# A change to a kernel

A Trainium2 kernel in Tile for eight cores. Each change is traced through the code before it is run; then its result is given, and at the end why.

## The inputs

From the reference program:

~~~python
D_MODEL = 1024
BATCH = 1
SEQ = 256
DEPTH = 2
GROUP_WIDTH = D_MODEL // 4
N_GROUPS = 5
MIX_WIDTH = N_GROUPS * GROUP_WIDTH
POOL_WINDOWS = (2, 4, 8, 16)
POOL_CH = GROUP_WIDTH // len(POOL_WINDOWS)
CONV_WIDTH = 31
SHORT_CONV_WIDTH = 3
DIFF_HEADS = 4
DIFF_HEAD_DIM = GROUP_WIDTH // (2 * DIFF_HEADS)
MEM_HEADS = 4
MEM_HEAD_DIM = GROUP_WIDTH // MEM_HEADS
N_MEM = 256
Q_BLOCK = 128
PEER_HEADS = 8
PEER_N_KEYS = 128
PEER_N_EXPERTS = PEER_N_KEYS * PEER_N_KEYS
PEER_TOPK = 16
PEER_QUERY_DIM = 256
PEER_HALF = PEER_QUERY_DIM // 2
PEER_CHUNK = 128
EPS = 1e-6
IN_COLS = 10 * GROUP_WIDTH
IN_SPLITS = (GROUP_WIDTH, 3 * GROUP_WIDTH, 6 * GROUP_WIDTH, 9 * GROUP_WIDTH)
kernel_name = 'hybrid_parallel_groups_peer_encoder'
_drawn_inputs = setup_float32
def setup_float32(seed: int = 0) -> dict:
    key = jax.random.key(0)
    ks = jax.random.split(key, 24)
    f32 = jnp.float32
    nrm = lambda k, shape, sc: jax.random.normal(k, shape, f32) * sc
    gain = lambda k, shape: 1.0 + 0.02 * jax.random.normal(k, shape, f32)
    L = DEPTH
    return {
        'x': nrm(ks[0], (BATCH, SEQ, D_MODEL), 1.0),
        'mem': nrm(ks[1], (BATCH, N_MEM, D_MODEL), 1.0),
        'norm_mix': gain(ks[2], (L, D_MODEL)),
        'w_in': nrm(ks[3], (L, D_MODEL, IN_COLS), D_MODEL ** -0.5),
        'pool_w': nrm(ks[4], (L, len(POOL_WINDOWS), POOL_CH, POOL_CH), POOL_CH ** -0.5),
        'pool_scale': 1.0 + 0.1 * jax.random.normal(ks[5], (L, GROUP_WIDTH), f32),
        'conv_dw': nrm(ks[6], (L, CONV_WIDTH, GROUP_WIDTH), CONV_WIDTH ** -0.5),
        'conv_ln_g': gain(ks[7], (L, GROUP_WIDTH)),
        'conv_ln_b': nrm(ks[8], (L, GROUP_WIDTH), 0.02),
        'conv_pw': nrm(ks[9], (L, GROUP_WIDTH, GROUP_WIDTH), GROUP_WIDTH ** -0.5),
        'diff_qk_norm': gain(ks[10], (L, 2, DIFF_HEAD_DIM)),
        'diff_lambda': nrm(ks[11], (L, 4, DIFF_HEAD_DIM), 0.1),
        'diff_subln': gain(ks[12], (L, 2 * DIFF_HEAD_DIM)),
        'sconv_w': nrm(ks[13], (L, SHORT_CONV_WIDTH, GROUP_WIDTH), SHORT_CONV_WIDTH ** -0.5),
        'mem_norm': gain(ks[14], (L, D_MODEL)),
        'w_mem_kv': nrm(ks[15], (L, D_MODEL, 2 * GROUP_WIDTH), D_MODEL ** -0.5),
        'mem_qk_norm': gain(ks[16], (L, 2, MEM_HEAD_DIM)),
        'group_norm': gain(ks[17], (L, MIX_WIDTH)),
        'w_out': nrm(ks[18], (L, MIX_WIDTH, D_MODEL), MIX_WIDTH ** -0.5),
        'norm_ffn': gain(ks[19], (L, D_MODEL)),
        'peer_wq': nrm(ks[20], (L, D_MODEL, PEER_HEADS * PEER_QUERY_DIM), D_MODEL ** -0.5),
        'peer_subkeys': nrm(ks[21], (L, PEER_HEADS, 2, PEER_N_KEYS, PEER_HALF), PEER_HALF ** -0.5),
        'peer_u': nrm(ks[22], (L, PEER_N_EXPERTS, D_MODEL), D_MODEL ** -0.5),
        'peer_v': nrm(ks[23], (L, PEER_N_EXPERTS, D_MODEL), 0.1),
    }
def setup_float32(seed=0):
    import zlib
    import numpy as np
    out = dict(_drawn_inputs(seed))
    spreads = {}
    factors = {'conv_ln_g': 4.754,
     'conv_ln_b': 5.908,
     'diff_qk_norm': 3.719,
     'diff_subln': 6.019,
     'mem_norm': 4.048,
     'mem_qk_norm': 4.144,
     'group_norm': 2.714,
     'norm_ffn': 7.435}
    for name, (base, spread) in spreads.items():
        noise = np.random.default_rng([zlib.crc32(name.encode()), seed]).standard_normal(out[name].shape)
        drawn = base * np.exp(spread * noise) if base else spread * noise
        out[name] = __import__('jax').numpy.asarray(drawn.astype(out[name].dtype))
    for name, factor in factors.items():
        out[name] = (out[name] * factor).astype(out[name].dtype)
    return out
def setup_inputs():
    return {k: jnp.asarray(v).astype(jnp.bfloat16) for k, v in setup_float32(0).items()}
~~~

## The kernel

This version passes the check below. Parts that the changes do not touch are left out, as marked.

~~~python
import math
import numpy as np
import ml_dtypes
import concourse.bass as bass
from concourse import mybir
ALU = mybir.AluOpType
AF = mybir.ActivationFunctionType
AX = mybir.AxisListType
f32 = mybir.dt.float32
bf = mybir.dt.bfloat16
i32 = mybir.dt.int32
u32 = mybir.dt.uint32
u16 = mybir.dt.uint16
G8 = [list(range(8))]
EPS = 1e-6
T = 16
def input_shard_spec():
    A = ("core_a", "core_b", "hbm")
    return {
        "peer_u": (None, A, None),
        "peer_v": (None, A, None),
        "peer_wq": (None, None, A),
# ... lines 23 to 28 left out
    }
def core_table():
    t = np.zeros((8, 128, 8), np.float32)
    for c in range(8):
# ... lines 33 to 41 left out
    return t
def pool_table():
    t = np.arange(256)
    out = np.zeros((4, 128, 2, 256), np.float32)
    for g, w in enumerate((2, 4, 8, 16)):
        lo = np.clip(t - w // 2, 0, 256)
        hi = np.clip(t + w // 2, 0, 256)
        m = ((t[:, None] >= lo[None]) & (t[:, None] < hi[None])) / (hi - lo)[None]
        m = m - np.eye(256)
        out[g] = m.reshape(2, 128, 256).transpose(1, 0, 2)
    return out.astype(ml_dtypes.bfloat16)
def block_ones(n, half):
    t = np.zeros((n, 2), np.float32)
    t[:half, 0] = 1
    t[half:, 1] = 1
    return t
DUMP = None
def kernel(tc, ins, outs):
    nc = tc.nc
    V, S, Pl, PE = nc.vector, nc.scalar, nc.gpsimd, nc.tensor
# ... lines 62 to 68 left out
    ):
        def dump(name, ap):
            if DUMP is not None:
                DUMP(nc, name, ap)
# ... lines 73 to 75 left out
        def pm(shape, dt=f32, name="mm"):
            return PM.tile(shape, dt, name=name, tag="mm")
        def pa(shape, dt=f32, name="acc"):
            return PA.tile(shape, dt, name=name, tag="acc")
        ld = nc.sync.dma_start
        identf = C.tile([128, 128], f32, name="identf")
        V.memset(identf[:], 1.0)
        Pl.affine_select(out=identf[:], in_=identf[:], pattern=[[-1, 128]], compare_op=ALU.is_equal,
                         fill=0.0, base=0, channel_multiplier=1)
        ident = C.tile([128, 128], bf, name="ident")
        V.tensor_copy(out=ident[:], in_=identf[:])
        onesf = C.tile([128, 128], f32, name="onesf")
        V.memset(onesf[:], 1.0)
        iot = C.tile([128, 128, T], bf, name="iot")
        Pl.iota(iot[:], [[1, 128], [0, T]], base=0, channel_multiplier=0, allow_small_or_imprecise_dtypes=True)
        xt = W.tile([128, 2, 1024], bf, name="xt", tag="big1")
        ld(out=xt[:], in_=ins["x"][0].rearrange("(c p) d -> p c d", p=128))
        cst = C.tile([128, 8], f32, name="cst")
        ld(out=cst[:], in_=nc.inline_tensor(core_table(), name="core_table")[bass.ds(pid, 1)].rearrange("c p k -> p (c k)"))
        band = C.tile([128, 2, 256], bf, name="band")
        blk64 = C.tile([128, 2], f32, name="blk64")
        V.tensor_copy(out=blk64[:, 0:1], in_=cst[:, 7:8])
        V.tensor_scalar(out=blk64[:, 1:2], in0=cst[:, 7:8], scalar1=-1.0, scalar2=1.0, op0=ALU.mult, op1=ALU.add)
        blk32 = C.tile([64, 2], f32, name="blk32")
# ... lines 100 to 102 left out
        def load_mix(l):
            w = {}
            w_in = ins["w_in"][l].rearrange("(k p) n -> p k n", p=128)
            wA = C.tile([128, 8, 160], bf, name=f"wA{l}", tag="w_wA")
            wB = C.tile([128, 8, 320], bf, name=f"wB{l}", tag="w_wB")
# ... lines 108 to 117 left out
            prm = C.tile([40, 128], bf, name=f"prm{l}", tag="w_prm")
# ... lines 119 to 141 left out
            pc = C.tile([128, 40], f32, name=f"pc{l}")
            V.tensor_copy(out=pc[:], in_=pp[:])
            w["pc"] = pc
            G = C.tile([128, 4], f32, name=f"G{l}")
# ... lines 146 to 148 left out
            cw = C.tile([34, 32], bf, name=f"cw{l}", tag="w_cw")
# ... lines 150 to 153 left out
            taps = C.tile([32, 34], f32, name=f"taps{l}")
            V.tensor_copy(out=taps[:], in_=cp[:])
            diag = C.tile([32, 31, 32], bf, name=f"diag{l}", tag="w_diag")
# ... lines 157 to 159 left out
            pw = C.tile([64, 32], bf, name=f"plw{l}", tag="w_plw")
            ld(out=pw[:], in_=ins["pool_w"][l, bass.ds(hd, 1), :, bass.ds(sd * 32, 32)].rearrange("g c d -> (g c) d"))
            w["plw"] = pw
            cpw = C.tile([128, 2, 256], bf, name=f"cpw{l}", tag="w_cpw")
            lg(out=cpw[:], in_=ins["conv_pw"][l].rearrange("(j p) d -> p j d", p=128))
            w["cpw"] = cpw
            lp = C.tile([128, 4, 32], bf, name=f"lp{l}", tag="w_lp")
            lg(out=lp[:], in_=ins["diff_lambda"][l:l + 1].partition_broadcast(128).rearrange("p o a b -> p (o a) b"))
            lm = C.tile([128, 2, 32], f32, name=f"lm{l}", tag="w_lm")
            V.tensor_tensor(out=lm[:], in0=lp[:, 0::2, :], in1=lp[:, 1::2, :], op=ALU.mult)
            ls = C.tile([128, 4], f32, name=f"ls{l}")
# ... lines 171 to 173 left out
            lam = C.tile([128, 1], f32, name=f"lam{l}")
            V.scalar_tensor_tensor(out=lam[:], in0=ls[:, 2:3], scalar=li, in1=ls[:, 3:4], op0=ALU.add, op1=ALU.subtract)
            w["lam"], w["li"] = lam, li
            sl = C.tile([128, 1], f32, name=f"sl{l}")
# ... lines 178 to 180 left out
            sg = C.tile([128, 2], f32, name=f"sg{l}")
# ... lines 182 to 185 left out
            woA = C.tile([128, 4, 2, 128], bf, name=f"woA{l}", tag="w_woA")
            woP = C.tile([64, 8, 2, 128], bf, name=f"woP{l}", tag="w_woP")
            woC = C.tile([128, 2, 128], bf, name=f"woC{l}", tag="w_woC")
# ... lines 189 to 197 left out
        def load_mem(l, w):
            wk = C.tile([128, 8, 128], bf, name=f"wkv{l}", tag="w_wkv")
            src = ins["w_mem_kv"][l].rearrange("(k p) n -> p k n", p=128)
            ld(out=wk[:, :, 0:64], in_=src[:, :, bass.ds(hd * 64, 64)])
            ld(out=wk[:, :, 64:128], in_=src[:, :, bass.ds(hd * 64 + 256, 64)])
            wh = C.tile([128, 2, 8, 128], bf, name=f"wkh{l}", tag="w_wkh")
            for k in range(8):
                g = w["pc"][:, 32 + k:33 + k]
                V.tensor_scalar(out=wh[:, 0, k], in0=wk[:, k], scalar1=g, scalar2=None, op0=ALU.mult)
                V.scalar_tensor_tensor(out=wh[:, 1, k], in0=wk[:, k], scalar=g, in1=wh[:, 0, k], op0=ALU.mult, op1=ALU.subtract)
            w["wkv"] = wh
        def load_route(l, w):
            wq = C.tile([128, 8, 256], bf, name=f"wq{l}")
            lg = nc.gpsimd.dma_start if l == 0 else ld
            lg(out=wq[:], in_=ins["peer_wq"][l].rearrange("(k p) n -> p k n", p=128))
            sk = C.tile([128, 2, 128], bf, name=f"sk{l}")
            lg(out=sk[:], in_=ins["peer_subkeys"][l, 0].rearrange("j k c -> k j c"))
            sp = pm([128, 2, 128], bf)
            for j in range(2):
                PE.transpose(sp[:, j], sk[:, j], ident[:])
            skT = C.tile([128, 2, 128], f32, name=f"skT{l}")
            S.copy(out=skT[:], in_=sp[:])
            w["wq"], w["skT"] = wq, skT
        uT = C.tile([128, 8, 2048], bf, name="uT")
        def load_u(l):
            for q in range(4):
                nc.sync.dma_start_transpose(out=uT[:, :, q * 512:(q + 1) * 512], in_=ins["peer_u"][l, q * 512:(q + 1) * 512, :])
        vt = C.tile([128, 16, 1024], bf, name="vt")
        def load_v(l, q0, q1, gate):
            v = ins["peer_v"][l].rearrange("(e p) d -> p e d", p=128)
            for q in range(q0, q1):
                V.tensor_copy(out=vt[0:1, 2 * q, 0:1], in_=gate)
                ld(out=vt[:, 2 * q:2 * q + 2], in_=v[:, 2 * q:2 * q + 2])
        def rsqrt(dst, src, shape, tag, iters=2):
            y = D.tile(shape, f32, name=tag + "y", tag=tag + "y")
            t = D.tile(shape, f32, name=tag + "t", tag=tag + "t")
            V.tensor_scalar(out=y[:].bitcast(i32), in0=src.bitcast(i32), scalar1=-0.5, scalar2=1597463007.0,
                            op0=ALU.mult, op1=ALU.add)
            for i in range(iters):
                V.scalar_tensor_tensor(out=t[:], in0=y[:], scalar=-0.5, in1=y[:], op0=ALU.mult, op1=ALU.mult)
                V.tensor_tensor(out=t[:], in0=t[:], in1=src, op=ALU.mult)
                V.scalar_tensor_tensor(out=(dst if i == iters - 1 else y[:]), in0=t[:], scalar=1.5, in1=y[:],
                                       op0=ALU.add, op1=ALU.mult)
        def rcol_of(ss, tag):
            r = D.tile([128, 2], f32, name=tag + "r", tag=tag + "r")
            rsqrt(r[:], ss, [128, 2], tag + "q")
            return r
        def rrow_of(r, tag, dt):
            dg = D.tile([128, 2, 128], f32, name="dg", tag="dg")
            ps = pm([128, 2, 128])
            for c in range(2):
                V.tensor_scalar(out=dg[:, c], in0=identf[:], scalar1=r[:, c:c + 1], scalar2=None, op0=ALU.mult)
                PE.matmul(ps[:, c], lhsT=onesf[:], rhs=dg[:, c], start=True, stop=True)
            row = D.tile([128, 256], dt, name=tag + "row", tag=tag + "row")
            S.copy(out=row[:], in_=ps[:].rearrange("p c t -> p (c t)"))
            return row
        w0 = load_mix(0)
        ld(out=band[:], in_=nc.inline_tensor(pool_table(), name="pool_table")[bass.ds(hd, 1)].rearrange("g p c t -> p (g c) t"))
        mt = W.tile([128, 2, 1024], bf, name="mt", tag="big2")
        nc.scalar.dma_start(out=mt[:], in_=ins["mem"][0].rearrange("(c p) d -> p c d", p=128))
        xs0 = W.tile([128, 2, 128], bf, name="xs0")
# ... lines 259 to 261 left out
        ss0 = C.tile([128, 4], f32, name="ss0")
        junk = W.tile([128, 1024], bf, name="junk", tag="oa")
        for c in range(2):
            S.activation(out=junk[:], in_=xt[:, c], func=AF.Square, scale=1.0 / 32, accum_out=ss0[:, c:c + 1])
        V.tensor_scalar(out=ss0[:, 0:2], in0=ss0[:, 0:2], scalar1=EPS, scalar2=None, op0=ALU.add)
        xall = D.tile([128, 8, 516], bf, name="xall", tag="xall")
# ... lines 268 to 278 left out
        xres = C.tile([128, 2, 128], f32, name="xres")
        V.tensor_copy(out=xres[:], in_=xs0[:])
        for c in range(2):
            S.activation(out=junk[:], in_=mt[:, c], func=AF.Square, scale=1.0 / 32, accum_out=ss0[:, 2 + c:3 + c])
        V.tensor_scalar(out=ss0[:, 2:4], in0=ss0[:, 2:4], scalar1=EPS, scalar2=None, op0=ALU.add)
        memT = C.tile([128, 8, 256], bf, name="memT")
# ... lines 285 to 291 left out
        rm = C.tile([128, 2], f32, name="rmem")
        V.tensor_copy(out=rm[:], in_=rmem[:])
        bias = C.tile([128, 256], f32, name="bias")
        Pl.iota(bias[:], [[-1, 256]], base=0, channel_multiplier=1, allow_small_or_imprecise_dtypes=True)
        V.tensor_scalar(out=bias[:], in0=bias[:], scalar1=cst[:, 0:1], scalar2=None, op0=ALU.add)
        S.activation(out=bias[:], in_=bias[:], func=AF.Abs)
        V.tensor_scalar(out=bias[:], in0=bias[:], scalar1=cst[:, 1:2], scalar2=None, op0=ALU.mult)
        kT = C.tile([128, 256], f32, name="kT")
        hpad = C.tile([32, 286], bf, name="hpad")
        V.memset(hpad[:], 0.0)
        spad = C.tile([32, 258], f32, name="spad")
        V.memset(spad[:], 0.0)
        def mem_kv(l, w):
            ps = pm([128, 2, 128])
            for c in range(2):
                for q in range(2):
                    for k in range(8):
                        PE.matmul(ps[:, c], lhsT=memT[:, k, c * 128:(c + 1) * 128], rhs=w["wkv"][:, q, k], start=(k + q == 0), stop=(k + q == 8))
            kv = C.tile([128, 2, 128], bf, name=f"kvm{l}", tag="w_kvm")
            kf = D.tile([128, 2, 64], f32, name="kvf", tag="kvf")
            for c in range(2):
                S.activation(out=kv[:, c, 64:128], in_=ps[:, c, 64:128], func=AF.Copy, scale=rm[:, c:c + 1])
                S.activation(out=kf[:, c], in_=ps[:, c, 0:64], func=AF.Copy, scale=rm[:, c:c + 1])
            sq = D.tile([128, 2, 64], f32, name="kvsq", tag="kvsq")
            V.tensor_tensor(out=sq[:], in0=kf[:], in1=kf[:], op=ALU.mult)
            st = D.tile([128, 2], f32, name="kvst", tag="kvst")
            V.tensor_reduce(out=st[:], in_=sq[:], axis=AX.X, op=ALU.add)
            V.tensor_scalar(out=st[:], in0=st[:], scalar1=1.0 / 64, scalar2=EPS, op0=ALU.mult, op1=ALU.add)
            rs = D.tile([128, 2], f32, name="kvrs", tag="kvrs")
            rsqrt(rs[:], st[:], [128, 2], "kvq")
            kn = C.tile([128, 2, 128], f32, name=f"kn{l}")
            V.memset(kn[:], 0.0)
            for c in range(2):
                V.tensor_scalar(out=kn[:, c, 64:128], in0=kf[:, c], scalar1=rs[:, c:c + 1], scalar2=None, op0=ALU.mult)
            w["kvm"] = kv
            tkm = pm([128, 2, 128])
            for c in range(2):
                PE.transpose(tkm[:, c], kn[:, c], identf[:])
            kmt = C.tile([128, 256], f32, name=f"kmt{l}", tag="w_kmt")
            S.copy(out=kmt[64:128], in_=tkm[64:128].rearrange("p c t -> p (c t)"))
            w["kmt"] = kmt
        mem_kv(0, w0)
        def mixer(l, w, xall, ssv, W):
# ... lines 335 to 350 left out
            rq = W.tile([128, 2], f32, name="rq")
            V.tensor_tensor(out=rq[:], in0=r[:], in1=cst[:, 2:4], op=ALU.mult)
            qk = W.tile([128, 256], f32, name="qk")
            qo = W.tile([128, 128], f32, name="qo")
            kvp = W.tile([128, 2, 128], bf, name="kvp")
            for c in range(2):
                S.activation(out=qk[:, 128 + 64 * c:192 + 64 * c], in_=psB[c][:, 128:192], func=AF.Copy, scale=r[:, c:c + 1])
            V.tensor_scalar(out=qo[:], in0=psB[0][:, 0:128], scalar1=rq[:, 0:1], scalar2=None, op0=ALU.mult)
            V.scalar_tensor_tensor(out=qk[:, 0:128], in0=psB[1][:, 0:128], scalar=rq[:, 1:2], in1=qo[:], op0=ALU.mult, op1=ALU.add)
            sq = W.tile([128, 8, 32], f32, name="sqk")
            V.tensor_tensor(out=sq[:].rearrange("p a b -> p (a b)"), in0=qk[:], in1=qk[:], op=ALU.mult)
            s8 = W.tile([128, 8], f32, name="s8")
            V.tensor_reduce(out=s8[:], in_=sq[:], axis=AX.X, op=ALU.add)
            mq = W.tile([128, 1], f32, name="mq")
            V.tensor_tensor(out=mq[:], in0=s8[:, 2:3], in1=s8[:, 3:4], op=ALU.add)
            V.tensor_scalar(out=s8[:, 2:4], in0=mq[:].broadcast_to([128, 2]), scalar1=0.5, scalar2=None, op0=ALU.mult)
            V.tensor_scalar(out=s8[:], in0=s8[:], scalar1=1.0 / 32, scalar2=EPS, op0=ALU.mult, op1=ALU.add)
            r8 = W.tile([128, 8], f32, name="r8")
            rsqrt(r8[:], s8[:], [128, 8], "r8")
            qkn = W.tile([128, 256], f32, name="qkn")
            V.tensor_tensor(out=qkn[:].rearrange("p (a b) -> p a b", b=32), in0=qk[:].rearrange("p (a b) -> p a b", b=32),
                            in1=r8[:].unsqueeze(2).broadcast_to([128, 8, 32]), op=ALU.mult)
            for c in range(2):
                S.activation(out=kvp[:, c], in_=psB[c][:, 192:320], func=AF.Copy, scale=r[:, c:c + 1])
            pA = W.tile([128, 256], f32, name="pA")
            V.tensor_tensor(out=pA[:], in0=psA[:], in1=rrow[:], op=ALU.mult)
            th = W.tile([32, 256], f32, name="th")
            S.activation(out=th[:], in_=pA[32:64], func=AF.Tanh, scale=0.5)
            t2 = W.tile([32, 256], f32, name="t2")
            V.scalar_tensor_tensor(out=t2[:], in0=th[:], scalar=1.0, in1=pA[0:32], op0=ALU.add, op1=ALU.mult)
            V.tensor_scalar(out=hpad[:, 15:271], in0=t2[:], scalar1=0.5, scalar2=None, op0=ALU.mult)
            cps = pm([128, 2, 32])
            for c in range(2):
                for k in range(31):
                    PE.matmul(cps[:, c], lhsT=hpad[:, c * 128 + k:c * 128 + k + 128], rhs=w["diag"][:, k], start=(k == 0), stop=(k == 30))
            cg = W.tile([32, 256], f32, name="cg")
            S.copy(out=cg[:], in_=pA[96:128])
            hh = W.tile([32, 256], f32, name="hh")
            S.copy(out=hh[:], in_=pA[64:96])
            bg = W.tile([32, 256], f32, name="bg")
            V.tensor_tensor(out=bg[:], in0=psG[:], in1=rrow[0:32], op=ALU.mult)
            pp = pm([64, 256])
            for c in range(2):
                PE.matmul(pp[:], lhsT=kvp[:, c, 64:128], rhs=band[:, c], start=(c == 0), stop=(c == 1))
            pl = W.tile([64, 256], bf, name="pl")
            S.copy(out=pl[:], in_=pp[:])
            py = pm([32, 256])
            PE.matmul(py[:], lhsT=w["plw"][:], rhs=pl[:], start=True, stop=True)
            csn = D.tile([128, 72], bf, name="csn", tag="csn")
            S.copy(out=csn[:, 0:64], in_=cps[:].rearrange("p c k -> p (c k)"))
            psn = D.tile([64, 256], bf, name="psn", tag="psn")
            psq = W.tile([64, 256], f32, name="psq")
            S.activation(out=psn[0:32], in_=py[:], func=AF.Copy, scale=w["sg"][0:32, 1:2])
            S.activation(out=psq[0:32], in_=py[:], func=AF.Square, scale=w["pc"][0:32, 21:22])
            Pl.tensor_tensor(out=spad[:, 1:257], in0=hh[:], in1=cg[:], op=ALU.mult)
            sa = W.tile([32, 256], f32, name="sa")
            tp = w["taps"]
            V.tensor_scalar(out=sa[:], in0=spad[:, 0:256], scalar1=tp[:, 31:32], scalar2=None, op0=ALU.mult)
            for i in (1, 2):
                V.scalar_tensor_tensor(out=sa[:], in0=spad[:, i:i + 256], scalar=tp[:, 31 + i:32 + i], in1=sa[:], op0=ALU.mult, op1=ALU.add)
            V.tensor_tensor(out=psq[32:64], in0=sa[:], in1=bg[:], op=ALU.mult)
            S.activation(out=psn[32:64], in_=psq[32:64], func=AF.Copy, scale=w["pc"][32:64, 1:2])
            Pl.tensor_tensor(out=psq[32:64], in0=psq[32:64], in1=psq[32:64], op=ALU.mult)
            tq = pa([128, 128])
            PE.transpose(tq[:], qkn[:, 0:128], identf[:])
            tk = pa([64, 2, 128])
            for c in range(2):
                PE.transpose(tk[:, c], qkn[:, 128 + 64 * c:192 + 64 * c], identf[:])
            S.copy(out=kT[64:128], in_=w["kmt"][64:128])
            S.copy(out=kT[0:64], in_=tk[:].rearrange("p c t -> p (c t)"))
            qz = W.tile([128, 3, 128], f32, name="qz")
            for j in (2, 0, 1):
                V.tensor_scalar(out=qz[:, j], in0=tq[:], scalar1=w["G"][:, j:j + 1], scalar2=None, op0=ALU.mult)
            scm = pa([128, 256])
            PE.matmul(scm[:], lhsT=qz[:, 2], rhs=kT[:], start=True, stop=True)
            sc = pa([128, 2, 256])
            for j in range(2):
                PE.matmul(sc[:, j], lhsT=qz[:, j], rhs=kT[:], start=True, stop=True)
            nm = W.tile([128, 3], f32, name="nm")
            z = W.tile([128, 3], f32, name="z")
            pr = W.tile([128, 3, 256], bf, name="pr")
            rz = W.tile([128, 4], f32, name="rz")
            sb = W.tile([128, 2, 256], f32, name="sb")
            V.tensor_reduce(out=nm[:, 2:3], in_=scm[:], axis=AX.X, op=ALU.max, negate=True)
            S.activation(out=pr[:, 2], in_=scm[:], func=AF.Exp, bias=nm[:, 2:3], accum_out=z[:, 2:3])
            for j in range(2):
                V.tensor_tensor(out=sb[:, j], in0=sc[:, j], in1=bias[:], op=ALU.add)
                V.tensor_reduce(out=nm[:, j:j + 1], in_=sb[:, j], axis=AX.X, op=ALU.max, negate=True)
                S.activation(out=pr[:, j], in_=sb[:, j], func=AF.Exp, bias=nm[:, j:j + 1], accum_out=z[:, j:j + 1])
            pst = pm([128, 2, 2])
            for c in range(2):
                PE.matmul(pst[:, c], lhsT=psq[:, c * 128:(c + 1) * 128], rhs=blk32[:], start=True, stop=True)
            V.tensor_copy(out=csn[:, 64:72].bitcast(f32), in_=pst[:].rearrange("p c g -> p (c g)"))
            crv = D.tile([128, 8, 72], bf, name="crv", tag="crv")
            prv = D.tile([64, 8, 256], bf, name="prv", tag="grv")
            with tc.collective(replica_groups=G8, shared_outs=[crv[:], prv[:]], sems=1) as cc:
                n = cc.remote_dma_broadcast_einops(crv[:].bitcast(u16), csn[:].bitcast(u16), remote_sem=cc.sems[0], repeat="R p f -> S p R f")
                n += cc.remote_dma_broadcast_einops(prv[:], psn[:], remote_sem=cc.sems[0], repeat="R p f -> S p R f")
                cc.wait_inc(cc.sems[0], n, acquire=[crv[:], prv[:]])
            load_v(l, 0, 2, crv[0:1, 0, 0:1])
            V.reciprocal(out=rz[:, 0:3], in_=z[:])
            V.tensor_tensor(out=rz[:, 3:4], in0=rz[:, 1:2], in1=w["lam"][:], op=ALU.mult)
            p1 = W.tile([128, 256], f32, name="p1")
            V.tensor_scalar(out=p1[:], in0=pr[:, 1], scalar1=rz[:, 3:4], scalar2=None, op0=ALU.mult)
            aa = W.tile([128, 256], bf, name="aa")
            V.scalar_tensor_tensor(out=aa[:], in0=pr[:, 0], scalar=rz[:, 0:1], in1=p1[:], op0=ALU.mult, op1=ALU.subtract)
            at = pa([128, 4, 128], bf)
            for c in range(2):
                PE.transpose(at[:, 2 + c], pr[:, 2, c * 128:(c + 1) * 128], ident[:])
            for c in range(2):
                PE.transpose(at[:, c], aa[:, c * 128:(c + 1) * 128], ident[:])
            aT = W.tile([128, 4, 128], bf, name="aT")
            S.copy(out=aT[:, 2:4], in_=at[:, 2:4])
            V.tensor_copy(out=aT[:, 0:2], in_=at[:, 0:2])
            ov = pa([128, 128])
            for c in range(2):
                PE.matmul(ov[:, 0:64], lhsT=aT[:, c], rhs=kvp[:, c, 0:64], start=(c == 0), stop=(c == 1))
            ovm = pa([128, 64])
            for c in range(2):
                PE.matmul(ovm[:], lhsT=aT[:, 2 + c], rhs=w["kvm"][:, c, 64:128], start=(c == 0), stop=(c == 1))
            osq = W.tile([128, 64], f32, name="osq")
            od = W.tile([128, 2], f32, name="od")
            S.activation(out=osq[:], in_=ov[:, 0:64], func=AF.Square, accum_out=od[:, 0:1])
            on = W.tile([128, 128], f32, name="on")
            S.activation(out=on[:, 64:128], in_=ovm[:], func=AF.Copy, scale=rz[:, 2:3])
            V.tensor_scalar(out=od[:, 0:1], in0=od[:, 0:1], scalar1=1.0 / 64, scalar2=EPS, op0=ALU.mult, op1=ALU.add)
            rsqrt(od[:, 1:2], od[:, 0:1], [128, 1], "od")
            V.tensor_scalar(out=on[:, 0:64], in0=ov[:, 0:64], scalar1=od[:, 1:2], scalar2=None, op0=ALU.mult)
            ot = pa([128, 128])
            PE.transpose(ot[:], on[:], identf[:])
            asn = D.tile([128, 132], bf, name="asn", tag="asn")
            asq = W.tile([128, 128], f32, name="asq")
            S.activation(out=asq[:], in_=ot[:], func=AF.Square, scale=w["sl"][:])
            V.tensor_scalar(out=asn[:, 0:128], in0=ot[:], scalar1=w["sg"][:, 0:1], scalar2=None, op0=ALU.mult)
            ast = pa([128, 2])
            PE.matmul(ast[:], lhsT=asq[:], rhs=blk64[:], start=True, stop=True)
            V.tensor_scalar(out=asn[:, 128:132].bitcast(f32), in0=ast[:], scalar1=1.0 / 256, scalar2=EPS / 4, op0=ALU.mult, op1=ALU.add)
            hc = W.tile([128, 2, 8, 32], f32, name="hc")
            mv = W.tile([128, 2, 2], f32, name="mv")
            bs = W.tile([128, 2, 6], f32, name="bs")
            for c in range(2):
                V.tensor_copy(out=hc[:, c], in_=crv[:, :, c * 32:(c + 1) * 32])
                V.bn_stats(out=bs[:, c], in_=hc[:, c].rearrange("p r k -> p (r k)"))
                V.bn_aggr(out=mv[:, c], in_=bs[:, c])
            ve = W.tile([128, 2], f32, name="ve")
            V.tensor_scalar(out=ve[:], in0=mv[:, :, 1], scalar1=EPS, scalar2=None, op0=ALU.add)
            rv = W.tile([128, 2], f32, name="rv")
            rsqrt(rv[:], ve[:], [128, 2], "lnq")
            hn = W.tile([128, 2, 256], bf, name="hn")
            for c in range(2):
                V.tensor_scalar(out=hn[:, c], in0=hc[:, c].rearrange("p r k -> p (r k)"), scalar1=mv[:, c, 0:1], scalar2=rv[:, c:c + 1], op0=ALU.subtract, op1=ALU.mult)
            hT = pm([128, 2, 2, 128], bf)
            for j in range(2):
                for c in range(2):
                    PE.transpose(hT[:, j, c], hn[:, c, j * 128:(j + 1) * 128], ident[:])
            si = W.tile([128, 2, 256], bf, name="si")
            zz = W.tile([128, 2, 256], f32, name="zz")
            tz = W.tile([128, 2, 256], f32, name="tz")
            for j in range(2):
                S.activation(out=zz[:, j], in_=hT[:, j].rearrange("p c t -> p (c t)"), func=AF.Identity, scale=w["pc"][:, 14 + j:15 + j],
                             bias=w["pc"][:, 16 + j:17 + j])
                S.activation(out=tz[:, j], in_=zz[:, j], func=AF.Tanh, scale=0.5)
            V.tensor_scalar(out=tz[:], in0=tz[:], scalar1=0.5, scalar2=0.5, op0=ALU.mult, op1=ALU.add)
            V.tensor_tensor(out=si[:], in0=tz[:], in1=zz[:], op=ALU.mult)
            gs = W.tile([128, 2, 3], f32, name="gs")
            yct = pm([128, 2, 256])
            for c in range(2):
                for j in range(2):
                    PE.matmul(yct[:, c], lhsT=si[:, j, c * 128:(c + 1) * 128], rhs=w["cpw"][:, j], start=(j == 0), stop=(j == 1))
            yj = W.tile([128, 256], f32, name="yj")
            for c in range(2):
                S.activation(out=yj[:], in_=yct[:, c], func=AF.Square, accum_out=gs[:, c, 2:3])
            ycs = pm([128, 2, 256])
            for m in range(2):
                for j in range(2):
                    PE.matmul(ycs[:, m], lhsT=w["cpw"][:, j, m * 128:(m + 1) * 128], rhs=si[:, j], start=(j == 0), stop=(j == 1))
            yc = W.tile([128, 2, 256], bf, name="yc")
            for m in range(2):
                S.activation(out=yc[:, m], in_=ycs[:, m], func=AF.Copy, scale=w["pc"][:, 12 + m:13 + m])
            V.tensor_reduce(out=gs[:, :, 0:2], in_=crv[:, :, 64:72].bitcast(f32).rearrange("p r (c g) -> p c g r", c=2), axis=AX.X, op=ALU.add)
            gm = W.tile([128, 6], f32, name="gm")
            V.tensor_scalar(out=gm[:], in0=gs[:].rearrange("p c g -> p (c g)"), scalar1=1.0 / 256, scalar2=EPS, op0=ALU.mult, op1=ALU.add)
            gr = W.tile([128, 2, 3], f32, name="gr")
            rsqrt(gr[:].rearrange("p c g -> p (c g)"), gm[:], [128, 6], "gr")
            for c in range(2):
                pg = pm([128, 3, 128])
                for R in range(8):
                    PE.matmul(pg[:, 0:2].rearrange("p g d -> p (g d)"), lhsT=prv[:, R, c * 128:(c + 1) * 128],
                              rhs=w["woP"][:, R].rearrange("p g d -> p (g d)"), start=(R == 0), stop=(R == 7))
                for j in range(2):
                    PE.matmul(pg[:, 2], lhsT=yc[:, j, c * 128:(c + 1) * 128], rhs=w["woC"][:, j], start=(j == 0), stop=(j == 1))
                for g in range(3):
                    V.scalar_tensor_tensor(out=xres[:, c], in0=pg[:, g], scalar=gr[:, c, g:g + 1], in1=xres[:, c], op0=ALU.mult, op1=ALU.add)
            arv = D.tile([128, 8, 132], bf, name="arv", tag="arv")
            with tc.collective(replica_groups=G8, shared_outs=[arv[:]], sems=1) as cc:
                n = cc.remote_dma_broadcast_einops(arv[:].bitcast(u16), asn[:].bitcast(u16), remote_sem=cc.sems[0], repeat="R p f -> S p R f")
                cc.wait_inc(cc.sems[0], n, acquire=[arv[:]])
            ga = W.tile([128, 2, 2], f32, name="ga")
            V.tensor_reduce(out=ga[:], in_=arv[:, :, 128:132].bitcast(f32).rearrange("p (h s) g -> p s g h", s=2), axis=AX.X, op=ALU.add)
            gb = W.tile([128, 2, 2], f32, name="gb")
            rsqrt(gb[:].rearrange("p c g -> p (c g)"), ga[:].rearrange("p c g -> p (c g)"), [128, 4], "ga")
            for c in range(2):
                pt = pa([128, 2, 128])
                for h in range(4):
                    PE.matmul(pt[:].rearrange("p g d -> p (g d)"), lhsT=arv[:, 2 * h + c, 0:128],
                              rhs=w["woA"][:, h].rearrange("p g d -> p (g d)"), start=(h == 0), stop=(h == 3))
                for g in range(2):
                    V.scalar_tensor_tensor(out=xres[:, c], in0=pt[:, g], scalar=gb[:, c, g:g + 1], in1=xres[:, c], op0=ALU.mult, op1=ALU.add)
            load_v(l, 2, 4, arv[0:1, 0, 0:1])
        def gather_x(gcol):
            xs = D.tile([128, 516], bf, name="xsn", tag="xsn")
            ps = pm([128, 2, 128])
            for c in range(2):
                PE.transpose(ps[:, c], xres[:, c], identf[:])
            pf = ps[:].rearrange("p c t -> p (c t)")
            S.activation(out=xs[:, 0:256], in_=pf, func=AF.Copy, scale=gcol)
            V.scalar_tensor_tensor(out=xs[:, 256:512], in0=pf, scalar=gcol, in1=xs[:, 0:256], op0=ALU.mult, op1=ALU.subtract)
            sj = D.tile([128, 128], f32, name="sj", tag="sj")
            s2 = D.tile([128, 2], f32, name="s2", tag="s2")
            for c in range(2):
                S.activation(out=sj[:], in_=xres[:, c], func=AF.Square, accum_out=s2[:, c:c + 1])
            V.tensor_scalar(out=xs[:, 512:516].bitcast(f32), in0=s2[:], scalar1=1.0 / 1024, scalar2=EPS / 8, op0=ALU.mult, op1=ALU.add)
            xa = D.tile([128, 8, 516], bf, name="xall", tag="xall")
            with tc.collective(replica_groups=G8, shared_outs=[xa[:]], sems=1) as cc:
                n = cc.remote_dma_broadcast_einops(xa[:].bitcast(u16), xs[:].bitcast(u16), remote_sem=cc.sems[0], repeat="R p f -> S p R f")
                cc.wait_inc(cc.sems[0], n, acquire=[xa[:]])
            ssv = D.tile([128, 2], f32, name="ssv", tag="ssv")
            V.tensor_reduce(out=ssv[:], in_=xa[:, :, 512:516].bitcast(f32).rearrange("p r c -> p c r"), axis=AX.X, op=ALU.add)
            return xa, ssv
        def ffn(l, w, xa, ssv, W):
            load_v(l, 4, 8, xa[0:1, 0, 0:1])
            r = rcol_of(ssv, "ff")
            qT = W.tile([128, 2, 256], f32, name="qT")
            for j in range(2):
                ps = pm([128, 256])
                for q in range(2):
                    for k in range(8):
                        PE.matmul(ps[:], lhsT=w["wq"][:, k, j * 128:(j + 1) * 128], rhs=xa[:, k, 256 * q:256 * q + 256], start=(k + q == 0), stop=(k + q == 8))
                (V.tensor_copy if j else S.copy)(out=qT[:, j], in_=ps[:])
                if j == 0:
                    rrow = rrow_of(r, "ff", bf)
            xn = W.tile([128, 8, 256], bf, name="xn")
            V.tensor_tensor(out=xn[:], in0=xa[:, :, 0:256], in1=rrow[:].unsqueeze(1).broadcast_to([128, 8, 256]), op=ALU.mult)
            scs = []
            for c in range(2):
                sc = pm([128, 2, 128])
                for j in range(2):
                    PE.matmul(sc[:, j], lhsT=qT[:, j, c * 128:(c + 1) * 128], rhs=w["skT"][:, j], start=True, stop=True)
                scs.append(sc)
            act = W.tile([128, 16, 256], bf, name="act")
            def umm(e2):
                ps = pa([128, 2, 256])
                for i in range(2):
                    e = 2 * e2 + i
                    for k in range(8):
                        PE.matmul(ps[:, i], lhsT=uT[:, k, e * 128:(e + 1) * 128], rhs=xn[:, k], start=(k == 0), stop=(k == 7))
                S.activation(out=act[:, 2 * e2:2 * e2 + 2], in_=ps[:], func=AF.Gelu)
            def topk(c):
                sc = scs[c]
                v1 = D.tile([128, 2, 16], f32, name="v1", tag=f"v1{c}")
                x1 = D.tile([128, 2, 16], u32, name="x1", tag=f"x1{c}")
                for j in range(2):
                    mr = D.tile([128, 128], f32, name="mr", tag=f"mr{j}")
# ... lines 614 to 618 left out
                cand = D.tile([128, 16, 16], f32, name="cand", tag="cand")
                V.tensor_tensor(out=cand[:], in0=v1[:, 0].unsqueeze(2).broadcast_to([128, 16, 16]),
                                in1=v1[:, 1].unsqueeze(1).broadcast_to([128, 16, 16]), op=ALU.add)
                best = D.tile([128, 16], f32, name="best", tag=f"best{c}")
                ci = D.tile([128, 16], u32, name="ci", tag=f"ci{c}")
                cv = cand[:].rearrange("p a b -> p (a b)")
                m2 = D.tile([128, 256], f32, name="m2", tag="m2")
# ... lines 626 to 630 left out
                rt = D.tile([128, 3, 16], bf, name="rt", tag=f"rt{c}")
                ex = D.tile([128, 16], f32, name="ex", tag=f"ex{c}")
                zz = D.tile([128, 2], f32, name="zg", tag=f"zg{c}")
                V.tensor_scalar(out=ex[:], in0=best[:], scalar1=best[:, 0:1], scalar2=r[:, c:c + 1], op0=ALU.subtract, op1=ALU.mult)
                S.activation(out=ex[:], in_=ex[:], func=AF.Exp, accum_out=zz[:, 0:1])
                ab = D.tile([128, 2, 16], u32, name="ab", tag=f"ab{c}")
                V.tensor_single_scalar(out=ab[:, 0], in_=ci[:], scalar=4, op=ALU.logical_shift_right)
                V.tensor_single_scalar(out=ab[:, 1], in_=ci[:], scalar=15, op=ALU.bitwise_and)
                abf = D.tile([128, 2, 16], bf, name="abf", tag=f"abf{c}")
                V.tensor_copy(out=abf[:], in_=ab[:])
                x1f = D.tile([128, 2, 16], bf, name="x1f", tag=f"x1f{c}")
                V.tensor_copy(out=x1f[:], in_=x1[:])
                E1 = D.tile([128, 2, 16, 16], bf, name="E1", tag="E1")
# ... lines 644 to 650 left out
                rrv = D.tile([16, 3, 8, 16], bf, name="rrv", tag=f"rrv{c}")
                with tc.collective(replica_groups=G8, shared_outs=[rrv[:]], sems=1) as cc:
                    n = cc.remote_dma_broadcast_einops(rrv[:], rt[:], remote_sem=cc.sems[0], rearrange="R (S p) f k -> S p f R k")
                    cc.wait_inc(cc.sems[0], n, acquire=[rrv[:]])
                return rrv
            H = W.tile([128, 16, 2, 128], bf, name="H")
            def slots(c, rrv):
                tr = pm([128, 3, T], bf)
                for i in range(3):
                    PE.transpose(tr[:, i], rrv[:, i].rearrange("p r k -> p (r k)"), ident[0:16, 0:16])
                sl = D.tile([128, 3, T], bf, name="slots", tag=f"slots{c}")
                S.copy(out=sl[:], in_=tr[:])
                oa = W.tile([128, 128, T], bf, name="oa", tag=f"oa{c}")
                ob = W.tile([128, 128, T], bf, name="ob", tag=f"ob{c}")
                V.tensor_tensor(out=oa[:], in0=iot[:], in1=sl[:, 0].unsqueeze(1).broadcast_to([128, 128, T]), op=ALU.is_equal)
                V.tensor_tensor(out=oa[:], in0=oa[:], in1=sl[:, 2].unsqueeze(1).broadcast_to([128, 128, T]), op=ALU.mult)
                V.tensor_tensor(out=ob[:], in0=iot[:], in1=sl[:, 1].unsqueeze(1).broadcast_to([128, 128, T]), op=ALU.is_equal)
                return oa, ob
            def gmat(c, o):
                oa, ob = o
                gsn = D.tile([128, 8, 16, T], bf, name="gsn", tag="gsn")
                for q in range(4):
                    ps = pm([128, 4, 128])
                    for t in range(4):
                        PE.matmul(ps[:, t], lhsT=ob[:, :, 4 * q + t], rhs=oa[:, :, 4 * q + t], start=True, stop=True)
                    (V.tensor_copy if q % 2 else S.copy)(
                        out=gsn[:, :, :, 4 * q:4 * q + 4].rearrange("p s i t -> p t (s i)"), in_=ps[:])
                grv = D.tile([128, 8, 16, T], bf, name="grv", tag="grv")
                with tc.collective(replica_groups=G8, shared_outs=[grv[:]], sems=1) as cc:
                    n = cc.remote_dma_broadcast_einops(grv[:].rearrange("p r i t -> p r (i t)"), gsn[:].rearrange("p s i t -> p s (i t)"), remote_sem=cc.sems[0], rearrange="R p S f -> S p R f")
                    cc.wait_inc(cc.sems[0], n, acquire=[grv[:]])
                V.tensor_tensor(out=H[:, :, c].rearrange("p i (r t) -> p i r t", t=T), in0=act[:, :, c * 128:(c + 1) * 128].rearrange("p i (r t) -> p i r t", t=T),
                                in1=grv[:].rearrange("p r i t -> p i r t"), op=ALU.mult)
            for e2 in range(5):
                umm(e2)
# ... lines 686 to 695 left out
            vsn = D.tile([128, 8, 2, 128], bf, name="vsn", tag="gsn")
            for c in range(2):
                for q in range(2):
                    ps = pa([128, 512])
                    for e in range(16):
                        PE.matmul(ps[:], lhsT=H[:, e, c], rhs=vt[:, e, q * 512:(q + 1) * 512], start=(e == 0), stop=(e == 15))
                    (V.tensor_copy if q else S.copy)(out=vsn[:, 4 * q:4 * q + 4, c, :], in_=ps[:].rearrange("p (s d) -> p s d", d=128))
            frv = D.tile([128, 8, 256], bf, name="frv", tag="frv")
            with tc.collective(replica_groups=G8, shared_outs=[frv[:]], sems=1) as cc:
                n = cc.remote_dma_broadcast_einops(frv[:], vsn[:].rearrange("p s c d -> p s (c d)"), remote_sem=cc.sems[0], rearrange="R p S f -> S p R f")
                cc.wait_inc(cc.sems[0], n, acquire=[frv[:]])
            ps = pm([128, 256])
            for R in range(8):
                PE.matmul(ps[:], lhsT=ident[:], rhs=frv[:, R], start=(R == 0), stop=(R == 7))
            V.tensor_tensor(out=xres[:], in0=ps[:].rearrange("p (c d) -> p c d", c=2), in1=xres[:], op=ALU.add)
        load_u(0)
        def mixer_(*a):
            with tc.sbuf_pool(name="mixw", bufs=1) as P_:
                mixer(*a, P_)
        def ffn_(*a):
            with tc.sbuf_pool(name="ffnw", bufs=1) as P_:
                ffn(*a, P_)
        mixer_(0, w0, xall, ss0[:, 0:2])
        xa, ssv = gather_x(w0["pc"][:, 30:31])
        w1 = load_mix(1)
        load_mem(1, w1)
        load_route(1, w1)
        mem_kv(1, w1)
        ffn_(0, w0, xa, ssv)
        xa, ssv = gather_x(w0["pc"][:, 31:32])
        mixer_(1, w1, xa, ssv[:])
        xa, ssv = gather_x(w1["pc"][:, 30:31])
        ffn_(1, w1, xa, ssv)
        xo = D.tile([128, 256], bf, name="xo", tag="xo")
        V.tensor_copy(out=xo[:], in_=xres[:].rearrange("p c d -> p (c d)"))
        xf = D.tile([128, 8, 256], bf, name="xf", tag="frv")
        with tc.collective(replica_groups=G8, shared_outs=[xf[:]], sems=1) as cc:
            n = cc.remote_dma_broadcast_einops(xf[:], xo[:], remote_sem=cc.sems[0], repeat="R p f -> S p R f")
            cc.wait_inc(cc.sems[0], n, acquire=[xf[:]])
        for c in range(2):
            ld(out=out[0, c * 128:(c + 1) * 128, :].rearrange("p (r d) -> p r d", r=8), in_=xf[:, :, c * 128:(c + 1) * 128])
~~~

## The check

Each version is built for the chip and then run in the instruction-level simulator with its race detector on. The run must end, and the outputs must be finite and agree with the reference within bounds. A version can fail by a data race, a semaphore race, a deadlock, NaN or inf, wrong values, a read of memory that it has not written, or a refusal by the build. The simulator fills memory that was never written with NaN and refuses most reads of bytes that still belong to an earlier tile. Tile gives a tile its slot at its first write; tiles of one tag take their slots in the order in which the code first writes them, while other ready work may be reordered; a deadlock over slots is found when the kernel is built.

## Change 1, to the kernel above

~~~diff
--- before.py
+++ after.py
@@ -411,6 +411,16 @@
             V.tensor_tensor(out=psq[32:64], in0=sa[:], in1=bg[:], op=ALU.mult)
             S.activation(out=psn[32:64], in_=psq[32:64], func=AF.Copy, scale=w["pc"][32:64, 1:2])
             Pl.tensor_tensor(out=psq[32:64], in0=psq[32:64], in1=psq[32:64], op=ALU.mult)
+            pst = pm([128, 2, 2])
+            for c in range(2):
+                PE.matmul(pst[:, c], lhsT=psq[:, c * 128:(c + 1) * 128], rhs=blk32[:], start=True, stop=True)
+            V.tensor_copy(out=csn[:, 64:72].bitcast(f32), in_=pst[:].rearrange("p c g -> p (c g)"))
+            crv = D.tile([128, 8, 72], bf, name="crv", tag="crv")
+            prv = D.tile([64, 8, 256], bf, name="prv", tag="grv")
+            with tc.collective(replica_groups=G8, shared_outs=[crv[:], prv[:]], sems=1) as cc:
+                n = cc.remote_dma_broadcast_einops(crv[:].bitcast(u16), csn[:].bitcast(u16), remote_sem=cc.sems[0], repeat="R p f -> S p R f")
+                n += cc.remote_dma_broadcast_einops(prv[:], psn[:], remote_sem=cc.sems[0], repeat="R p f -> S p R f")
+                cc.wait_inc(cc.sems[0], n, acquire=[crv[:], prv[:]])
             tq = pa([128, 128])
             PE.transpose(tq[:], qkn[:, 0:128], identf[:])
             tk = pa([64, 2, 128])
@@ -437,16 +447,6 @@
                 V.tensor_tensor(out=sb[:, j], in0=sc[:, j], in1=bias[:], op=ALU.add)
                 V.tensor_reduce(out=nm[:, j:j + 1], in_=sb[:, j], axis=AX.X, op=ALU.max, negate=True)
                 S.activation(out=pr[:, j], in_=sb[:, j], func=AF.Exp, bias=nm[:, j:j + 1], accum_out=z[:, j:j + 1])
-            pst = pm([128, 2, 2])
-            for c in range(2):
-                PE.matmul(pst[:, c], lhsT=psq[:, c * 128:(c + 1) * 128], rhs=blk32[:], start=True, stop=True)
-            V.tensor_copy(out=csn[:, 64:72].bitcast(f32), in_=pst[:].rearrange("p c g -> p (c g)"))
-            crv = D.tile([128, 8, 72], bf, name="crv", tag="crv")
-            prv = D.tile([64, 8, 256], bf, name="prv", tag="grv")
-            with tc.collective(replica_groups=G8, shared_outs=[crv[:], prv[:]], sems=1) as cc:
-                n = cc.remote_dma_broadcast_einops(crv[:].bitcast(u16), csn[:].bitcast(u16), remote_sem=cc.sems[0], repeat="R p f -> S p R f")
-                n += cc.remote_dma_broadcast_einops(prv[:], psn[:], remote_sem=cc.sems[0], repeat="R p f -> S p R f")
-                cc.wait_inc(cc.sems[0], n, acquire=[crv[:], prv[:]])
             load_v(l, 0, 2, crv[0:1, 0, 0:1])
             V.reciprocal(out=rz[:, 0:3], in_=z[:])
             V.tensor_tensor(out=rz[:, 3:4], in0=rz[:, 1:2], in1=w["lam"][:], op=ALU.mult)
@@ -454,6 +454,21 @@
             V.tensor_scalar(out=p1[:], in0=pr[:, 1], scalar1=rz[:, 3:4], scalar2=None, op0=ALU.mult)
             aa = W.tile([128, 256], bf, name="aa")
             V.scalar_tensor_tensor(out=aa[:], in0=pr[:, 0], scalar=rz[:, 0:1], in1=p1[:], op0=ALU.mult, op1=ALU.subtract)
+            mv = W.tile([128, 2, 2], f32, name="mv")
+            bs = W.tile([128, 2, 6], f32, name="bs")
+            hc = W.tile([128, 2, 8, 32], bf, name="hc")
+            Pl.tensor_copy(out=hc[:], in_=crv[:, :, 0:64].rearrange("p r (c k) -> p c r k", c=2))
+            for c in range(2):
+                V.bn_stats(out=bs[:, c], in_=hc[:, c].rearrange("p r k -> p (r k)"))
+            for c in range(2):
+                V.bn_aggr(out=mv[:, c], in_=bs[:, c])
+            ve = W.tile([128, 2], f32, name="ve")
+            V.tensor_scalar(out=ve[:], in0=mv[:, :, 1], scalar1=EPS, scalar2=None, op0=ALU.add)
+            rv = W.tile([128, 2], f32, name="rv")
+            rsqrt(rv[:], ve[:], [128, 2], "lnq")
+            hn = W.tile([128, 2, 256], bf, name="hn")
+            for c in range(2):
+                V.tensor_scalar(out=hn[:, c], in0=hc[:, c].rearrange("p r k -> p (r k)"), scalar1=mv[:, c, 0:1], scalar2=rv[:, c:c + 1], op0=ALU.subtract, op1=ALU.mult)
             at = pa([128, 4, 128], bf)
             for c in range(2):
                 PE.transpose(at[:, 2 + c], pr[:, 2, c * 128:(c + 1) * 128], ident[:])
@@ -476,29 +491,6 @@
             V.tensor_scalar(out=od[:, 0:1], in0=od[:, 0:1], scalar1=1.0 / 64, scalar2=EPS, op0=ALU.mult, op1=ALU.add)
             rsqrt(od[:, 1:2], od[:, 0:1], [128, 1], "od")
             V.tensor_scalar(out=on[:, 0:64], in0=ov[:, 0:64], scalar1=od[:, 1:2], scalar2=None, op0=ALU.mult)
-            ot = pa([128, 128])
-            PE.transpose(ot[:], on[:], identf[:])
-            asn = D.tile([128, 132], bf, name="asn", tag="asn")
-            asq = W.tile([128, 128], f32, name="asq")
-            S.activation(out=asq[:], in_=ot[:], func=AF.Square, scale=w["sl"][:])
-            V.tensor_scalar(out=asn[:, 0:128], in0=ot[:], scalar1=w["sg"][:, 0:1], scalar2=None, op0=ALU.mult)
-            ast = pa([128, 2])
-            PE.matmul(ast[:], lhsT=asq[:], rhs=blk64[:], start=True, stop=True)
-            V.tensor_scalar(out=asn[:, 128:132].bitcast(f32), in0=ast[:], scalar1=1.0 / 256, scalar2=EPS / 4, op0=ALU.mult, op1=ALU.add)
-            hc = W.tile([128, 2, 8, 32], f32, name="hc")
-            mv = W.tile([128, 2, 2], f32, name="mv")
-            bs = W.tile([128, 2, 6], f32, name="bs")
-            for c in range(2):
-                V.tensor_copy(out=hc[:, c], in_=crv[:, :, c * 32:(c + 1) * 32])
-                V.bn_stats(out=bs[:, c], in_=hc[:, c].rearrange("p r k -> p (r k)"))
-                V.bn_aggr(out=mv[:, c], in_=bs[:, c])
-            ve = W.tile([128, 2], f32, name="ve")
-            V.tensor_scalar(out=ve[:], in0=mv[:, :, 1], scalar1=EPS, scalar2=None, op0=ALU.add)
-            rv = W.tile([128, 2], f32, name="rv")
-            rsqrt(rv[:], ve[:], [128, 2], "lnq")
-            hn = W.tile([128, 2, 256], bf, name="hn")
-            for c in range(2):
-                V.tensor_scalar(out=hn[:, c], in0=hc[:, c].rearrange("p r k -> p (r k)"), scalar1=mv[:, c, 0:1], scalar2=rv[:, c:c + 1], op0=ALU.subtract, op1=ALU.mult)
             hT = pm([128, 2, 2, 128], bf)
             for j in range(2):
                 for c in range(2):
@@ -512,6 +504,19 @@
                 S.activation(out=tz[:, j], in_=zz[:, j], func=AF.Tanh, scale=0.5)
             V.tensor_scalar(out=tz[:], in0=tz[:], scalar1=0.5, scalar2=0.5, op0=ALU.mult, op1=ALU.add)
             V.tensor_tensor(out=si[:], in0=tz[:], in1=zz[:], op=ALU.mult)
+            ot = pa([128, 128])
+            PE.transpose(ot[:], on[:], identf[:])
+            asn = D.tile([128, 132], bf, name="asn", tag="asn")
+            asq = W.tile([128, 128], f32, name="asq")
+            S.activation(out=asq[:], in_=ot[:], func=AF.Square, scale=w["sl"][:])
+            V.tensor_scalar(out=asn[:, 0:128], in0=ot[:], scalar1=w["sg"][:, 0:1], scalar2=None, op0=ALU.mult)
+            ast = pa([128, 2])
+            PE.matmul(ast[:], lhsT=asq[:], rhs=blk64[:], start=True, stop=True)
+            V.tensor_scalar(out=asn[:, 128:132].bitcast(f32), in0=ast[:], scalar1=1.0 / 256, scalar2=EPS / 4, op0=ALU.mult, op1=ALU.add)
+            arv = D.tile([128, 8, 132], bf, name="arv", tag="arv")
+            with tc.collective(replica_groups=G8, shared_outs=[arv[:]], sems=1) as cc:
+                n = cc.remote_dma_broadcast_einops(arv[:].bitcast(u16), asn[:].bitcast(u16), remote_sem=cc.sems[0], repeat="R p f -> S p R f")
+                cc.wait_inc(cc.sems[0], n, acquire=[arv[:]])
             gs = W.tile([128, 2, 3], f32, name="gs")
             yct = pm([128, 2, 256])
             for c in range(2):
@@ -541,10 +546,6 @@
                     PE.matmul(pg[:, 2], lhsT=yc[:, j, c * 128:(c + 1) * 128], rhs=w["woC"][:, j], start=(j == 0), stop=(j == 1))
                 for g in range(3):
                     V.scalar_tensor_tensor(out=xres[:, c], in0=pg[:, g], scalar=gr[:, c, g:g + 1], in1=xres[:, c], op0=ALU.mult, op1=ALU.add)
-            arv = D.tile([128, 8, 132], bf, name="arv", tag="arv")
-            with tc.collective(replica_groups=G8, shared_outs=[arv[:]], sems=1) as cc:
-                n = cc.remote_dma_broadcast_einops(arv[:].bitcast(u16), asn[:].bitcast(u16), remote_sem=cc.sems[0], repeat="R p f -> S p R f")
-                cc.wait_inc(cc.sems[0], n, acquire=[arv[:]])
             ga = W.tile([128, 2, 2], f32, name="ga")
             V.tensor_reduce(out=ga[:], in_=arv[:, :, 128:132].bitcast(f32).rearrange("p (h s) g -> p s g h", s=2), axis=AX.X, op=ALU.add)
             gb = W.tile([128, 2, 2], f32, name="gb")
@@ -557,7 +558,7 @@
                 for g in range(2):
                     V.scalar_tensor_tensor(out=xres[:, c], in0=pt[:, g], scalar=gb[:, c, g:g + 1], in1=xres[:, c], op0=ALU.mult, op1=ALU.add)
             load_v(l, 2, 4, arv[0:1, 0, 0:1])
-        def gather_x(gcol):
+        def gather_x(gcol, pre=None):
             xs = D.tile([128, 516], bf, name="xsn", tag="xsn")
             ps = pm([128, 2, 128])
             for c in range(2):
@@ -570,6 +571,8 @@
             for c in range(2):
                 S.activation(out=sj[:], in_=xres[:, c], func=AF.Square, accum_out=s2[:, c:c + 1])
             V.tensor_scalar(out=xs[:, 512:516].bitcast(f32), in0=s2[:], scalar1=1.0 / 1024, scalar2=EPS / 8, op0=ALU.mult, op1=ALU.add)
+            if pre is not None:
+                S.activation(out=sj[0:1, 0:1], in_=s2[0:1, 0:1], func=pre)
             xa = D.tile([128, 8, 516], bf, name="xall", tag="xall")
             with tc.collective(replica_groups=G8, shared_outs=[xa[:]], sems=1) as cc:
                 n = cc.remote_dma_broadcast_einops(xa[:].bitcast(u16), xs[:].bitcast(u16), remote_sem=cc.sems[0], repeat="R p f -> S p R f")
@@ -722,7 +725,7 @@
         load_route(1, w1)
         mem_kv(1, w1)
         ffn_(0, w0, xa, ssv)
-        xa, ssv = gather_x(w0["pc"][:, 31:32])
+        xa, ssv = gather_x(w0["pc"][:, 31:32], AF.Exp)
         mixer_(1, w1, xa, ssv[:])
         xa, ssv = gather_x(w1["pc"][:, 30:31])
         ffn_(1, w1, xa, ssv)
~~~

### Trace

1. Hunks in order.
 - Hunk 1: `pst`, the csn stats copy and the crv/prv collective move up, to just after `Pl.tensor_tensor(out=psq[32:64]...)`. Tags touched: "mm", crv, grv.
 - Hunk 2: removes them from after the softmax; `load_v(l, 0, 2, crv[0:1, 0, 0:1])` stays.
 - Hunk 3: the layer-norm statistics move up, before `at`; `hc` becomes bf16 [128,2,8,32], filled by one `Pl.tensor_copy`; bn_stats runs twice, then bn_aggr twice.
 - Hunk 4: removes the old `ot`/`asn`/`ast` and statistics.
 - Hunk 5: `ot`…`ast` and the arv collective are placed after `si`.
 - Hunk 6: removes the old arv collective.
 - Hunks 7 to 9: `gather_x` gains `pre`; one call passes `AF.Exp`, adding an ACT write to `sj[0:1, 0:1]`.

2. Are the operands of the moved `pst` written? `psq[0:32]` comes from the Square on `py`; `psq[32:64]` from V then Pl. `blk32` is set up in the preamble (partly left out). `csn[:, 0:64]` comes from `cps`, and `psn` rows 0:32 and 32:64 from two activations. All precede the new place. The collective sends 72 columns: 64 plus 8 bf16, which are 4 f32; `pst` is [128,2,2], so 4. Every byte is written.

3. Does the "mm" order change? Before: cps, pp, py, pst, hT. Between py and the old pst only `pa` tiles are made (tq, tk, scm, sc). So the mm sequence is identical. The acc sequence was tq, tk, scm, sc, at, ov, ovm, ot, ast, pt, pt; it remains so, since hT, yct, ycs and pg are mm. Orders within each tag are unchanged.

4. Could the cross-tag order deadlock? `ot` now stands after hT, and depends on `on`, which depends on ov/ovm, at, `aa`. hT depends on hn, which depends on crv only. The acc chain does not need an mm tile; the mm chain yct needs si, from hT. `pg` needs `gr`, from crv and yct. `pt` needs arv and gb. No edge runs from the mm chain into acc before pt's xres accumulation, where pg's readers precede it in code. No cycle.

5. Does the earlier collective on prv clash with the grv tag? In mixer 1 the slot's previous holder is grv of ffn 0's last `gmat`, read by the H multiply. H feeds vsn, frv, xres, then gather_x, all before mixer 1 can compute psn. A remote core's write needs this core's readiness; `shared_outs=[crv[:], prv[:]]` declares the buffers and is unchanged. The following grv waits for prv's readers, the pg matmuls. The crv slot is likewise reused only across layers.

6. Collective order: before crv, arv, xall; after crv, arv, xall. All eight cores run the same code, so the sequence matches. arv now precedes pg's reading of prv; arv has its own tag. arv waits on asn, which is local. Does anything arv needs wait for pg? No: `at` to `ast` needs pr, the softmax sums `z`, kvp, kvm, parameters and PSUM slots.

7. `hc` copy: is it legal? `Pl.tensor_copy` reads crv (SBUF) and writes hc (SBUF); no PSUM, so GpSimd may. Input view: `crv[:, :, 0:64]` is [128,8,64], rearranged to [128, c=2, r=8, k=32] with steps 32, 72, 1; hc is [128,2,8,32]. Shapes match. First trip c=0, r=0: columns 0..31; c=1, r=7: 7·72+32..63. The old `crv[:, :, c*32:(c+1)*32]` gave the same elements. crv is bf16, so a bf16 hc holds identical values and loses nothing.

8. bf16 into `bn_stats`: does the output stay f32? `bs` [128,2,6] and `mv` [128,2,2] are f32. The vector engine converts streams to FP32 internally, as the Trainium skill's VectorE page says. Free size is 256 elements, as before. `hn` reads bf16 hc with f32 [P,1] scalars mv and rv, both the same dtype. Is `hc[:, c].rearrange("p r k -> p (r k)")` contiguous? r step 32, k 32: yes.

9. DVE queue order: could the new statistics block, waiting on crv, hold up something the crv exchange needs? V's csn copy precedes the collective. The statistics need crv, which needs every core's send; each send precedes its V wait. The later V work (`aT` copy, od, asn) only sits behind. No cycle.

10. Neighbouring Pl instructions: the psq square, the collective's issues, then the hc copy. The copy reads partitions written by remote DMA, gated by `cc.wait_inc(..., acquire=[crv[:], prv[:]])`. psq partitions 32:64 are read by PE through a Tile dependency. `load_v`'s gate also reads crv, after the acquire.

11. `pre`: `S.activation(out=sj[0:1, 0:1], in_=s2[0:1, 0:1], func=pre)`. sj is [128,128] f32, s2 [128,2], already written by both accumulations. Is the exponential finite? s2 is a sum of squares of 128 residual values in x's core shard of columns at token 0. After a PEER layer the residual may be large: `exp(s2)` overflows f32 when s2 exceeds about 88.7. x alone gives about 128 for 128 unit-normal entries, so s2 is likely over 88, and mixer plus PEER (norm_ffn factor 7.435, peer_v 0.1) add more.

12. Does that inf reach anything? `sj` is scratch: its readers are none; the next gather_x rewrites it by Square over [128,128]. The value goes to no output. "NaN or inf on the way" matters if the simulator checks every written value for finiteness. The stated check says the outputs must be finite; NaN fill marks unwritten memory. Yet the run may stop on a non-finite ACT write. Whether s2 exceeds 88.7 on some core: eight cores hold 8 column blocks of 128, each s2 near 128 with spread 16 from x alone, plus added variance. Overflow is practically certain on at least one core.

13. SBUF: hc shrinks from 2048 to 1024 bytes per partition; no other tile is added.

14. Weighing: every move closes on order, shape and dtype. The sole finding is step 12's inf, dead but produced certainly. A simulator looking for NaN or inf on the way meets it at the second gather_x. The failure letter explicitly covers inf arising on the way, and the data make overflow near certain. The forecast is a non-finite value at `sj[0:1, 0:1]`, with a pass possible if only outputs are inspected.

Verdict before the run: it produces NaN or inf (chance of passing: 35 in 100).

### Result

The version produced NaN or inf.

~~~text
concourse.bass_interp.WorkerFailure: Worker process crashed during simulation: 1 (exit code 1), 2 (exit code 1), 4 (exit code 1), 5 (exit code 1), 6 (exit code 1), 7 (exit code 1), 8 (exit code 1)
Worker 1 raised bass_rust.NonfiniteError: dt.float32@s2_1505_set:[[2, 1], [1, 1]]_acted has 1 nonfinite elements, 100%
(The other workers' errors are in this exception's `raised`, and on stderr.)
~~~

## Trying a fix

Steps 11 and 12 found this fault. `s2_1505` with its one nonfinite element is the one-element input of `func=pre`, and "acted" fits its result; 1, 2, 4 to 8 are workers. The repair bounds the exponent and keeps the Exp call after both sums; `pre` is passed once.

~~~diff
--- before.py
+++ after.py
@@ -573,5 +573,5 @@
             V.tensor_scalar(out=xs[:, 512:516].bitcast(f32), in0=s2[:], scalar1=1.0 / 1024, scalar2=EPS / 8, op0=ALU.mult, op1=ALU.add)
             if pre is not None:
-                S.activation(out=sj[0:1, 0:1], in_=s2[0:1, 0:1], func=pre)
+                S.activation(out=sj[0:1, 0:1], in_=s2[0:1, 0:1], func=pre, scale=-1.0 / 1024)
             xa = D.tile([128, 8, 516], bf, name="xall", tag="xall")
             with tc.collective(replica_groups=G8, shared_outs=[xa[:]], sems=1) as cc:
~~~

`s2` is a sum of squares, so the exponent is at most 0 and Exp returns a value between 0 and 1 for every finite sum. The engine, the operands and their order stay as they were, and no tile is added. Mixer 0 already ran the moved collectives and statistics; the remaining risk is chiefly a race or wrong values that show only in layer 1 or at the end, which weighs little. Chance of passing: 91 in 100.

The patched version passed the check.

The run confirms that bounding the exponent clears the fault and that the moved collectives and statistics pass with it; it was not run on a chip. The patch cures the overflow and gives up nothing: Exp still runs at the same place. The core's scaled share of the mean square, already written to `xs[:, 512:516]`, is a smaller input that would keep Exp finite while it stays below about 88.7; that variant was not run. No hunk was tested alone.

## Why change 1 failed

ScalarE computes func(scale * in + bias), as the Trainium skill's ScalarE page states, so an unscaled sum of squares enters the exponential whole. Before the change the sum met no exponential here, and the softmax calls subtract the row maximum first.

On a chip the inf would sit in one scratch element that no output reads, so only the checker objects.

The trace in hindsight. The forecast was right for the right cause. Steps 11 and 12 decided it, and their finding holds: an unscaled sum, which `x` alone would put near 128, against a limit of about 88.7, with the result written to a scratch element.

Step 14 is unsupported where it says that the failure wording explicitly covers inf arising on the way, and step 12 quotes such wording: the printed check lists only "NaN or inf" and asks for finite outputs. The open doubt of step 12, whether a dead non-finite ACT write stops the run, is settled: it does.

The claim that at least one core overflows is borne out by worker 1's error. The size of the residual after mixer and PEER was an estimate. Step 2 rested on the partly left-out setup of `blk32`; the patched version keeps every reordering and passed, so the findings of steps 2 to 10 that no order or operand fails hold in the simulator.

To carry over. When a change adds an activation on scratch data, seemingly for its side effect, evaluate the function at the real size of its input: the simulator rejects a non-finite result even where nothing reads it.
